# A change to a kernel

A Trainium2 kernel in raw Bass. Each change is traced through the code before it is run; then its result is given, and at the end why.

## The inputs

From the reference program:

~~~python
D_MODEL = 1024
BATCH = 1
SEQ = 512
DEPTH = 2
N_MIXERS = 2
N_NSA_LAYERS = (DEPTH + 1) // 2
N_HGRN_LAYERS = DEPTH // 2
NSA_HEADS = 16
NSA_KV_GROUPS = 4
NSA_GROUP_SIZE = NSA_HEADS // NSA_KV_GROUPS
NSA_HEAD_DIM = D_MODEL // NSA_HEADS
NSA_Q_DIM = NSA_HEADS * NSA_HEAD_DIM
NSA_KV_DIM = NSA_KV_GROUPS * NSA_HEAD_DIM
NSA_IN_DIM = NSA_Q_DIM + 6 * NSA_KV_DIM + 3 * NSA_HEADS
CMP_BLOCK = 32
CMP_STRIDE = 16
SEL_BLOCK = 64
N_SELECT = 8
WINDOW = 512
Q_BLOCK = 32
FORCED_SCORE = 1.0e4
REL_BUCKETS = 32
REL_MAX_DISTANCE = 1024
HGRN_EXPAND = 128
HGRN_HEADS = D_MODEL // HGRN_EXPAND
HGRN_KEY_DIM = HGRN_EXPAND
HGRN_VALUE_DIM = D_MODEL // HGRN_HEADS
HGRN_F_DIM = HGRN_HEADS * HGRN_KEY_DIM
HGRN_IN_DIM = 2 * HGRN_F_DIM + 2 * D_MODEL
HGRN_CHUNK = 32
MOE_GROUPS = 4
MOE_EXPERTS_PER_GROUP = 4
MOE_EXPERTS = MOE_GROUPS * MOE_EXPERTS_PER_GROUP
MOE_TOP_K = 2
MOE_FF = 512
MOE_ROW_BLOCK = 128
NORM_EPS = 1e-6
HEAD_DIM = 64
D_FF = 2752
A_HEADS = 6
A_WIDTH = 384
def setup_inputs(seed=0):
    out = dict(first_inputs(seed))
    for name, value in second_inputs(seed + 1).items():
        if name != "x":
            out[name + "_2"] = value
    return out
def setup_inputs(seed=0):
    import zlib
    import numpy as np
    out = dict(_drawn_inputs(seed))
    spreads = {}
    factors = {'norm_g': 3.33,
     'nsa_q_gain': 8.0,
     'nsa_k_gain': 8.0,
     'nsa_cmp_pe': 6.578,
     'hgrn_lower_bounds': 7.655,
     'hgrn_out_gain': 6.9,
     'ffn1_norm_2': 3.292,
     'rwkv_a0_2': 2.866,
     'rwkv_k_k_2': 8.0,
     'rwkv_k_a_2': 4.81,
     'rwkv_ln_w_2': 5.805,
     'rwkv_ln_b_2': 8.0,
     'rwkv_vres_mu_2': 44.427,
     'rwkv_v0_2': 67.989,
     'dsa_kv_norm_2': 8.0,
     'ffn2_norm_2': 4.671,
     'final_norm_2': 22.117}
    for name, (base, spread) in spreads.items():
        noise = np.random.default_rng([zlib.crc32(name.encode()), seed]).standard_normal(out[name].shape)
        drawn = base * np.exp(spread * noise) if base else spread * noise
        out[name] = jnp.asarray(drawn.astype(out[name].dtype))
    for name, factor in factors.items():
        out[name] = (out[name] * factor).astype(out[name].dtype)
    return out
~~~

## The kernel

This version passes the check below. Parts that the changes do not touch are left out, as marked.

~~~python
from contextlib import ExitStack
from itertools import chain
import numpy as np
import concourse.bass as bass
from concourse import mybir
ALU = mybir.AluOpType
ACT = mybir.ActivationFunctionType
F32 = mybir.dt.float32
F32R = mybir.dt.float32r
I32 = mybir.dt.int32
AX = mybir.AxisListType.X
NEG = -1.0e30
# ... lines 13 to 16 left out
ARENA = 26240
AEND = ARENA - 2048
NB = 23
NE = 16
# ... lines 21 to 51 left out
    def mark(self, *key):
        self.n += self.step
        if key:
            self.table[key] = self.n
        return self.sem, self.step
    def also(self, *key):
        self.table[key] = self.n
    def at(self, *key):
        return self.sem, self.table[key] if self.final else 0
# ... lines 61 to 63 left out
    def wait_ge(self, sem, value):
        if value > self.known.get(id(sem), 0):
            self.known[id(sem)] = value
            self.e.wait_ge(sem, value)
    def chain(self):
        self.wait_ge(self.sem, self.n)
# ... lines 70 to 83 left out
    def take(self, key, *ends):
        i = self.n % len(self.bufs)
        self.n += 1
        self.place[key], self.before_it[key], self.ends[i] = i, self.ends[i], ends
        return self.bufs[i]
    def buf(self, key):
        return self.bufs[self.place.get(key, 0)]
    def before(self, key):
        return [signal.at(*event) for signal, *event in self.before_it[key]]
# ... lines 93 to 97 left out
def by_pairs(x):
    return x.rearrange("p (b a) -> p a b", a=2)
def in_halves(x):
    return x.rearrange("p (a b) -> p a b", a=2)
# ... lines 102 to 114 left out
def build(nc, T, out):
    ctx = ExitStack()
    with ctx:
        def sb(name, shape, dt=F32):
            return ctx.enter_context(nc.sbuf_tensor(name, shape, dt))
        def sem(name):
            return ctx.enter_context(nc.semaphore(name))
        def both(name, n):
            with nc.sbuf_tensor(name, [128, n], F32) as a:
                pass
            return a, sb(name + "_r", [128, n], F32R)
        slot_bufs = [sb(f"slot{i}", [128, SLOT])[:, :] for i in range(NSLOT)]
        xT = sb("xT", [128, 8, 512])
# ... lines 128 to 130 left out
        small = sb("small", [128, NSMALL])
        const = sb("const", [128, NCONST])
        masks = sb("masks", [128, 7, 128], I32)
        modv = sb("modv", [128, 4, 24])
# ... lines 135 to 141 stand in the diff
        skew = nc.dram_tensor("skew", (16, 128 * 641), F32).ap()
        hrow = nc.dram_tensor("hrow", (512, 1024), F32).ap()
        yrow = [nc.dram_tensor(f"yrow{i}", (NG * 128, 1024), F32).ap() for i in range(2)]
        pe, act, dve, pool = (Engine(sem(f"{n}_done")) for n in ("pe", "act", "dve", "pool"))
        sp = Engine(sem("sp_none"))
# ... lines 147 to 165 left out
        slots = ring(list(zip(slot_bufs, weights_in)))
# ... lines 167 to 172 left out
            def take(self, key, *ends):
                return all_banks.take((self.stage, key), *ends)
            def buf(self, key):
                return all_banks.buf((self.stage, key))
            def before(self, key):
                return all_banks.before((self.stage, key))
# ... lines 179 to 201 left out
        def sm(name, a=0, b=None):
            o, w = SOFF[name]
            return small[:, o + a:o + (w if b is None else b)]
# ... lines 205 to 207 left out
        ident, ones, blk = cn("ident"), cn("ones"), cn("blk")
        eps, geps, ceps, qeps = tiny[:, 0:1], tiny[:, 1:2], tiny[:, 2:3], tiny[:, 3:4]
        cond, corners = tiny[:, 8:16], which[:, 0:1]
# ... lines 211 to 223 left out
        def tiles_job(src, kt=8, n=4):
            return (src, n * kt * 128, [(j * kt * 128 + k * 128, min(4, kt - k) * 128) for j in range(n)
                                        for k in range(0, kt, 4)])
        def halves_job(src, order=(1, 0)):
# ... lines 228 to 230 left out
        def fetch(s, key, src, cols, *ends):
            buf, arrived = slots.take(key, *ends)
            for end in slots.before(key):
                sp.wait_ge(*end)
            s.dma_start(buf[:, 0:cols], src).then_inc(*arrived.mark(*key))
# ... lines 236 to 246 left out
        def cut_hi(a, c, i):
# ... lines 248 to 251 left out
            src, arrived = slots.buf((c.name, "job", j))
            act.wait_ge(*arrived.at(c.name, "job", j))
# ... lines 254 to 256 left out
            a.activation(hi[:, 0:w], src[:, off:off + w], ACT.Copy).then_inc(*act.mark(c.name, "hi", i))
        def cut_lo(v, c, i):
# ... lines 259 to 262 left out
            src, _ = slots.buf((c.name, "job", j))
# ... lines 264 to 267 left out
        def lin3_pe(p, c, ps, pieces, name, count, rh, rl, end, kt=8, ready=None, first=0, stacked=False):
# ... lines 269 to 310 left out
        def tok3_pe(p, c, ps, pieces, name, width, rh, rl, end, ready=None):
# ... lines 312 to 344 left out
        def rms_act(a, name, ps, m, dst, bias=None, split=False):
# ... lines 346 to 360 left out
        def rms_dve(v, name, m, dst, gain, bias=None, lo=None):
# ... lines 362 to 364 left out
            def whole(k):
# ... lines 366 to 372 left out
                if lo is not None and bias is not None:
                    dve.chain()
                    v.tensor_scalar(b, b, bias[:, k:k + 1], None, ALU.add).then_inc(*dve.mark(name, "whole", k))
# ... lines 376 to 418 left out
        def norm_col_pe(p, m, ps):
# ... lines 420 to 427 left out
            t.then_inc(*pe.mark(n, "col"))
        def norm_col_act(a, m, ps):
            n = m.name
            act.wait_ge(*pe.at(n, "col"))
# ... lines 432 to 440 left out
        def norm_row_pe(p, m, ps):
# ... lines 442 to 446 left out
            p.matmul(bank, ones, m.diag.rearrange("p a b -> p (a b)"), start=True, stop=True, skip_group_check=True) \
                .then_inc(*pe.mark(n, "row"))
        def norm_row_act(a, m, ps):
            n = m.name
            act.wait_ge(*pe.at(n, "row"))
            a.activation(rs_row, ps.buf((n, "row")), ACT.Copy).then_inc(*act.mark(n, "row"))
        def group_pe(p, key, ps, mat, sq):
            bank = ps.take((*key, "ssq"), (act, *key, "root"))
            for e in ps.before((*key, "ssq")):
                pe.wait_ge(*e)
            pe.wait_ge(*act.at(*key, "sq"))
            p.matmul(bank[:, 0:sq.shape[-1]], mat, sq, start=True, stop=True, skip_group_check=True) \
                .then_inc(*pe.mark(*key, "ssq"))
        def group_act(a, key, ps, src, sq, rs, n):
            a.activation(sq, src, ACT.Square).then_inc(*act.mark(*key, "sq"))
# ... lines 462 to 464 left out
        def group_dve(v, key, dst, src, rs, gain):
# ... lines 466 to 468 left out
            if gain is None:
                v.tensor_tensor(dst, src, rs, ALU.mult).then_inc(*dve.mark(*key, "normed"))
            else:
                v.scalar_tensor_tensor(out=dst, in0=src, scalar=gain, in1=rs, op0=ALU.mult, op1=ALU.mult) \
                    .then_inc(*dve.mark(*key, "normed"))
        def factors_pe(p, bank, sq, count, at):
            for i in at:
                for t4 in range(4):
                    o = 2 * (t4 * count + i)
# ... lines 478 to 540 stand in the diff
        pre.slices = [(arena[:, 4096 + i * SLOT:4096 + (i + 1) * SLOT], weights_in[NSLOT + i]) for i in range(4)]
        ar = Arena(20480)
        pre.sq, pre.rs, pre.tmp = [ar.f(512), ar.f(512)], ar.f(512), [ar.f(512), ar.f(512)]
        arow = arena[:, ARENA - 1152:ARENA - 640]
        pre.rrow, pre.OH, pre.tbl = ar.f(640), ar.f(640), ar.f(16)
        pre.z = arena[:, 0:4096].rearrange("p (k t) -> p k t", k=8)
        pre.ps = Banks("pre")
        pre.cuts = None
        def pre_sp(s, cuts):
# ... lines 550 to 556 stand in the diff
            fetch_job(s, cuts, 1)
            for dst, src in ((small[:, EARLY:], T["small"][:, EARLY:]), (masks[:, :, :], T["masks"]),
                             (pre.OH[0:33, :], T["onehot"]), (pre.tbl[0:33, :], T["tbl"])):
                s.dma_start(dst, src).then_inc(*inputs_in.mark("all"))
# ... lines 561 to 572 left out
        def pre_row_pe(p):
            pe.wait_ge(*inputs_in.at("all"))
            for hf in range(2):
                bank = pre.ps.take(("row", hf), (dve, "pre", "row", hf))
                for e in pre.ps.before(("row", hf)):
                    pe.wait_ge(*e)
                p.matmul(bank[0:16, 0:320], pre.tbl[0:33, :], pre.OH[0:33, hf * 320:hf * 320 + 320], start=True,
                         stop=True, skip_group_check=True).then_inc(*pe.mark("pre", "row", hf))
        def pre_act(a, cuts):
            act.wait_ge(*consts_in.at("all"))
            act.wait_ge(*dve.at("pre", "consts"))
            a.activation(cond, sm("c"), ACT.Silu).then_inc(*act.mark("cond"))
            act.wait_ge(*x_in.at("all"))
            for k in range(8):
                if k > 1:
                    act.wait_ge(*pe.at("pre", "ssq", k - 2))
# ... lines 589 to 596 stand in the diff
            for k in range(8):
                act.wait_ge(*dve.at("pre", "z", k))
                a.activation(hTr[:, k, :], pre.z[:, k, :], ACT.Identity, scale=Acol[:, 0, k:k + 1], bias=modv[:, 0, k:k + 1]) \
                    .then_inc(*act.mark("pre", "h", k))
        def pre_dve(v, cuts, lo):
            v.memset(eps, 1e-6).then_inc(*dve.mark())
            v.memset(geps, 64e-5).then_inc(*dve.mark())
            v.memset(qeps, 64e-6).then_inc(*dve.mark())
# ... lines 605 to 611 stand in the diff
            dve.wait_ge(*act.at("pre", "root"))
            v.reciprocal(pre.rs, pre.rs).then_inc(*dve.mark())
# ... lines 614 to 621 stand in the diff
            def whole(k):
                if k > 1:
                    dve.wait_ge(*dve.at("pre", "lo", k - 2))
                v.tensor_scalar(pre.tmp[k % 2], pre.z[:, k, :], Acol[:, 0, k:k + 1], modv[:, 0, k:k + 1], ALU.mult, ALU.add) \
# ... lines 626 to 632 left out
        def pre_row_dve(v):
            for hf in range(2):
                dve.wait_ge(*pe.at("pre", "row", hf))
                v.tensor_copy(pre.rrow[0:16, hf * 320:hf * 320 + 320], pre.ps.buf(("row", hf))[0:16, 0:320]) \
                    .then_inc(*dve.mark("pre", "row", hf))
        nsa = Stage("nsa")
        ar = Arena()
        ar.at = 8192
        nsa.hl = Arena().r(8, 512)
        nsa.q = ar.f(8, 512)
        nsa.ks, nsa.kw = ar.f(2, 512), ar.f(2, 512)
        nsa.vt = ar.f(4, 512)
        nsa.gate = ar.f(4, 48)
        nsa.kcmp, nsa.vcmp = ar.f(2, 32), ar.f(2, 4, 64)
        nsa.hid = ar.f(4, 32)
        nsa.pev = ar.f(2)
        nsa.qr, nsa.qs, nsa.qneg = ar.f(8, 4, 2), ar.f(8, 4, 2), ar.f(8, 4, 2)
        mark = ar.at
        nsa.kcf, nsa.vcf = ar.f(1056), ar.f(1056)
        nsa.kc, nsa.vc = (x[:, 0:1024].rearrange("p (a b) -> p a b", a=2) for x in (nsa.kcf, nsa.vcf))
        nsa.raw = [[ar.f(512), ar.f(512)] for _ in range(2)]
        nsa.cmpw = ar.f(2, 32, 64)
        nsa.csq, nsa.crs = (nsa.kcf[:, i:i + 64].rearrange("p (a b) -> p a b", a=2) for i in (0, 64))
        nsa.cuts = Cuts("nsa", [tiles_job(T["nsa"][i]) for i in range(4)]
                        + [tiles_job(T["nsa"][5][:, 0:1024], n=1), rows_job(T["nsa"][4], 512)])
        nsa.ps = Banks("nsa")
        def bias_skew(s, side):
            sp.wait_ge(*bias_row_out.at("all"))
            s.dma_start(bass.AP(skew.tensor, 8 * side * 82048, [[82048, 8], [641, 128], [1, 640]]),
                        bass.AP(rdram.tensor, 8 * side * 640, [[640, 8], [0, 128], [1, 640]])).then_inc(*skewed[side].mark("all"))
        def bias_load(s, side):
            sp.wait_ge(*skewed[side].at("all"))
            s.dma_start(Rb[:, 8 - 8 * side:16 - 8 * side, :],
                        bass.AP(skew.tensor, 8 * side * 82048 + 127, [[640, 128], [82048, 8], [1, 512]])) \
                .then_inc(*bias_in[side].mark("all"))
        def nsa_norm(i):
            dst = (nsa.ks if i < 2 else nsa.kw)[:, i % 2, :] if i < 4 else nsa.q[:, i - 4, :]
            return dst, sm("k_gain", 1, 2) if i < 2 else sm("k_gain", 2, 3) if i < 4 else sm("q_gain")
        def nsa_proj_sp(s):
            fetch_job(s, nsa.cuts, 2)
            sp.wait_ge(*dve.at("pre", "row", 1))
            s.dma_start(rdram, pre.rrow[0:16, :]).then_inc(*bias_row_out.mark("all"))
# ... lines 675 to 677 left out
            sp.wait_ge(*dve.at("pre", "lo", 7))
            sp.wait_ge(*pe.at("ada col", 0, 0))
            s.dma_start(nsa.cmpw.rearrange("p a b c -> p (a b c)"), T["cmp1"]).then_inc(*cmp_in.mark("all"))
            for j in range(4, 6):
# ... lines 682 to 689 stand in the diff
                for e in nsa.ps.before(("q sums", i)):
# ... lines 691 to 708 stand in the diff
                    pe.wait_ge(*e)
                pe.wait_ge(*act.at("nsa", "hid", 1, 1))
                p.matmul(bank[:, 0:31], sm("w2k"), nsa.hid[:, aa, 0:31], start=True, stop=True, skip_group_check=True) \
                    .then_inc(*pe.mark("nsa", "kcmp", aa))
                bank = nsa.ps.take(("vcmp", aa), (dve, "nsa", "vcmp", aa))
                for e in nsa.ps.before(("vcmp", aa)):
                    pe.wait_ge(*e)
                for z in range(4):
                    half = z % 2
                    t = p.matmul(bank[32 * z:32 * z + 31, 0:64], nsa.hid[:, 2 + aa, 0:31], sm("w2v", half * 64, half * 64 + 64),
                                 start=True, stop=True, skip_group_check=True)
                t.then_inc(*pe.mark("nsa", "vcmp", aa))
            pieces = iter(range(len(nsa.cuts.pieces)))
            lin3_pe(p, nsa.cuts, nsa.ps, pieces, ("nsa", "raw"), 4, hTr, nsa.hl, lambda i: (act, "nsa", "raw", i),
                    ready=lambda k: dve.at("pre", "lo", k))
            pre_row_pe(p)
            for i in range(12):
                lin3_pe(p, nsa.cuts, nsa.ps, pieces, ("nsa", "proj", i), 1, hTr, nsa.hl,
                        lambda _: (act, "nsa", "norm", i, "sq"))
                if 0 < i < 5:
                    group_pe(p, ("nsa", "norm", i - 1), nsa.ps, blk, nsa.raw[(i - 1) % 2][0])
# ... lines 730 to 743 stand in the diff
            pe.wait_ge(*act.at("nsa", "sigmoid"))
            for t4 in range(4):
# ... lines 746 to 751 stand in the diff
            for i in range(4):
                cut_hi(a, c, 2 * i + 3)
                cut_hi(a, c, 2 * i + 4)
                act.wait_ge(*pe.at("nsa", "raw", i))
                a.activation(in_halves((nsa.kc if i < 2 else nsa.vc)[:, i % 2, :]), by_pairs(nsa.ps.buf(("nsa", "raw", i))),
                             ACT.Copy).then_inc(*act.mark("nsa", "raw", i))
            def squares(i):
                sq, bank = in_halves(nsa.raw[i % 2][0]), by_pairs(nsa.ps.buf(("nsa", "proj", i, 0)))
                act.wait_ge(*pe.at("nsa", "proj", i, 0))
                if i < 4:
                    a.activation(in_halves(nsa_norm(i)[0]), bank, ACT.Copy).then_inc(*act.mark())
                else:
                    a.activation(in_halves(nsa_norm(i)[0]), bank, ACT.Identity, scale=nsa_norm(i)[1]).then_inc(*act.mark())
# ... lines 765 to 767 left out
            def root(i):
                if i < 4:
# ... lines 770 to 773 left out
                    a.activation(rs, nsa.ps.buf(("nsa", "norm", i, "ssq")), ACT.Sqrt, scale=1.0 / 64, bias=eps) \
                        .then_inc(*act.mark("nsa", "norm", i, "root"))
                else:
                    act.wait_ge(*pe.at("nsa", "q sums", i))
                    a.activation(nsa.qr[:, i - 4].rearrange("p a b -> p (a b)"), nsa.ps.buf(("q sums", i))[:, 0:8], ACT.Sqrt,
                                 bias=qeps).then_inc(*act.mark("nsa", "q root", i))
            for i in range(12):
                cut_hi(a, c, 2 * i + 11)
                if i > 1:
                    root(i - 2)
                cut_hi(a, c, 2 * i + 12)
# ... lines 785 to 794 stand in the diff
            cut_hi(a, c, 35)
            for aa in range(2):
                act.wait_ge(*pe.at("nsa", "kcmp", aa))
                a.activation(nsa.kcmp[:, aa, 0:31], nsa.ps.buf(("kcmp", aa))[:, 0:31], ACT.Copy) \
                    .then_inc(*act.mark("nsa", "kcmp", aa))
            for aa in range(2):
# ... lines 801 to 814 stand in the diff
                act.wait_ge(*pe.at("nsa", "v"))
                a.activation(nsa.vt[:, t4, :], nsa.ps.buf(("nsa", "v", t4)), ACT.Copy).then_inc(*act.mark("nsa", "v", t4))
        def nsa_proj_dve(v):
            c = nsa.cuts
            dve.wait_ge(*inputs_in.at("all"))
            for buf, of in ((nsa.kcf, "pe_k"), (nsa.vcf, "pe_v")):
                v.tensor_copy(buf[:, 1024:1056], sm(of)).then_inc(*dve.mark())
# ... lines 822 to 826 left out
            def norm(i):
                dst, gain = nsa_norm(i)
                group_dve(v, ("nsa", "norm", i), dst, dst, nsa.raw[i % 2][1], gain)
            for i in range(12):
# ... lines 831 to 839 stand in the diff
            cut_lo(v, c, 35)
            for aa in range(2):
                dve.wait_ge(*pe.at("nsa", "vcmp", aa))
                dve.wait_ge(*dve.at("nsa", "vcmp zero"))
                for z in range(4):
                    zs = slice(32 * z, 32 * z + 31)
                    v.tensor_copy(nsa.vcmp[zs, aa, z, :], nsa.ps.buf(("vcmp", aa))[zs, 0:64]) \
                        .then_inc(*dve.mark("nsa", "vcmp", aa))
            cut_lo(v, c, 36)
# ... lines 849 to 862 stand in the diff
                dve.wait_ge(*pe.at("nsa", "v"))
                v.tensor_copy(nsa.vt[:, t4, :], nsa.ps.buf(("nsa", "v", t4))).then_inc(*dve.mark("nsa", "v", t4))
        ar.at = mark
        att = Stage("att")
        att.units = [(tile, qt) for tile in range(8) for qt in range(4)]
        att.raw, att.cmp = wbuf[:, 2048:2304], wbuf[:, 3840:4096]
        att.rows = [by_branch(x) for x in (wbuf[:, 2304:2816], wbuf[:, 2816:3840], ar.f(1536), ar.f(2048))]
        att.turned = [ar.f(1536), ar.f(2048)]
        att.st = [ar.f(24) for _ in range(4)]
        att.rooted = [wbuf[:, i * 1024:i * 1024 + 1024].rearrange("p (a b) -> p a b", a=2) for i in range(2)]
        att.ps = banks(0, 1, 2, 3, 4, 5)
        att.ada = banks(6)
        att.out = banks(7)
        att.lo = arena_r[:, 8192:12288].rearrange("p (k t) -> p k t", k=8)
# ... lines 877 to 881 left out
        def att_gates(tile, b):
            h = att_head(tile, 0)
            return nsa.gate[:, :, h * 3 + b:h * 3 + b + 13:12]
# ... lines 885 to 892 left out
        def att_turned(u):
# ... lines 894 to 899 stand in the diff
            def scores(u):
# ... lines 901 to 904 left out
                for b in (1, 2):
                    keys = nsa.ks if b == 1 else nsa.kw
                    for half, rows in enumerate(halves):
# ... lines 908 to 942 left out
            def values(u):
                tile, qt = att.units[u]
                if qt == 0:
                    att.out.take(tile, (dve, "att", "o lo", tile))
# ... lines 947 to 956 left out
                for b in (1, 2):
                    pe.wait_ge(*act.at("att", "turned", u, b if qt > 1 else 0, 1))
                    for k in range(qt + 1):
                        for half, rows in enumerate(halves):
# ... lines 961 to 965 left out
            n = len(att.units)
# ... lines 967 to 988 stand in the diff
                for half in range(2):
                    i = 2 * (b - 1) + half
                    act.wait_ge(*dve.at("att", "biased", u, b, half))
                    a.activation(pb[:, half], pb[:, half], ACT.Exp, scale=-1.0, bias=c[:, i:i + 1],
# ... lines 993 to 1018 left out
                    a.activation(hTr[:, tile, :], att.out.buf(tile), ACT.Copy).then_inc(*act.mark("att", "o hi", tile))
# ... lines 1020 to 1025 stand in the diff
                    exps(s, 1)
                if 0 <= t < n:
# ... lines 1028 to 1040 left out
                    cut_hi(a, cuts, 0)
                    cut_hi(a, cuts, 1)
# ... lines 1043 to 1056 stand in the diff
                pb, c = att.rows[qt][:, b - 1], att.st[qt]
                w = (qt + 1) * 128
# ... lines 1059 to 1069 left out
            def cmp_bias(u):
                tile = att.units[u][0]
                c = att.st[0]
                dve.wait_ge(*bias_in[tile // 4].at("all"))
# ... lines 1074 to 1096 left out
            def scale(u):
# ... lines 1098 to 1109 left out
                for b in (1, 2):
                    gates = att_gates(tile, b)[:, qt, :]
# ... lines 1112 to 1125 left out
                    dve.wait_ge(*act.at("att", "o hi", tile))
                    v.tensor_tensor(att.lo[:, tile, :], att.out.buf(tile), hTr[:, tile, :].bitcast(F32), ALU.subtract) \
                        .then_inc(*dve.mark("att", "o lo", tile))
            n = len(att.units)
# ... lines 1130 to 1135 stand in the diff
                    bias(s, 2)
                    if att.units[s][1] == 0:
# ... lines 1138 to 1140 left out
                if s == n:
                    cut_lo(v, cuts, 0)
# ... lines 1143 to 1153 stand in the diff
                pool.wait_ge(*bias_in[tile // 4].at("all"))
                pool.wait_ge(*act.at("nsa", "q root", tile + 4))
# ... lines 1156 to 1191 left out
        def res_dve(v, m, gate, moe):
            edge(dve, m.name)
            route_early_dve(v, moe)
            for i in range(8):
# ... lines 1196 to 1201 left out
                v.scalar_tensor_tensor(out=in_halves(xT[:, i, :]), in0=by_pairs(m.ps.buf((m.name, "out", i))),
                                       scalar=gate[:, i:i + 1],
                                       in1=in_halves(xT[:, i, :]), op0=ALU.mult, op1=ALU.add).then_inc(*dve.mark(m.name, "out", i))
# ... lines 1205 to 1270 left out
        def moe_sp(s, m):
            n = m.name
            def rows(*t4s):
                for t4 in t4s:
                    sp.wait_ge(*m.row_end(t4, 1))
                    s.dma_start(hrow[t4 * 128:t4 * 128 + 128, :], m.rows[:, t4, :]).then_inc(*tokens_out.mark(n, "all"))
            expert = {}
            def load(b, i):
                dst, arrived = m.w.take((b, i), (act, n, "hi", b, i, 3), (dve, n, "lo", b, i, 3))
                for e in m.w.before((b, i)):
                    sp.wait_ge(*e)
                which = bass.ds(expert[b] + NE * m.l, 1) if b in expert else slice(NE * m.l + b, NE * m.l + b + 1)
                src = T["moe"][which, i, :, :].rearrange("a p c -> (a p) c")
                s.dma_start(dst, src).then_inc(*arrived.mark(n, "w", b, i))
            def up(b):
                if b == NE:
                    sp.wait_ge(*dve.at(n, "experts"))
# ... lines 1288 to 1293 left out
            for i, ends in enumerate(slots.ends):
                for signal, *event in ends:
                    sp.wait_ge(*signal.at(*event))
                load(0, i)
            for eng in (pe, act, dve):
                sp.wait_ge(*eng.at(n, "cuts used"))
# ... lines 1300 to 1302 left out
            sp.wait_ge(*pe.at(n, "row", 3, 1))
            load(1, 1)
            sp.wait_ge(*pe.at(n, "x turned", 0, 1))
            sp.wait_ge(*tokens_out.at(n, "all"))
            sp.wait_ge(*gathered[1].at(n, 1))
# ... lines 1308 to 1312 left out
            for part in range(2):
                sp.wait_ge(*act.at(n, "hi", NB - 1, part, 3))
                sp.wait_ge(*dve.at(n, "lo", NB - 1, part, 3))
        def moe_hi(a, m, piece):
            n, (b, part, j) = m.name, piece
            src, arrived = m.w.buf((b, part))
# ... lines 1319 to 1323 left out
        def moe_lo(v, m, piece):
            n, (b, part, j) = m.name, piece
            src, _ = m.w.buf((b, part))
# ... lines 1327 to 1357 left out
        def moe_pe(p, m):
# ... lines 1359 to 1409 left out
            def index():
                bank = m.rps.take("index", (dve, n, "index"))
                for e in m.rps.before("index"):
                    pe.wait_ge(*e)
                pe.wait_ge(*dve.at(n, "one hot"))
                for i in range(8):
                    t = p.matmul(bank[:, 0:NB + 1], m.Lt[:, i, :], m.Rt[:, i, :], start=i == 0, stop=i == 7,
                                 skip_group_check=True)
                t.then_inc(*pe.mark(n, "index"))
# ... lines 1419 to 1933 left out
        hg.raw = Arena(2560).f(1024)
        ar = Arena(4 * 4096)
        hg.R0, hg.rows = ar.f(2, 8, 128), ar.f(2, 8, 128)
# ... lines 1937 to 1939 left out
        hg.after, hg.diag1 = hg.places[:, 0:128], hg.places[:, 288:320]
# ... lines 1941 to 1951 left out
        hg.ps = Banks("hgrn")
# ... lines 1953 to 1957 left out
        hg.cuts.next = hg.out
# ... lines 1959 to 2055 left out
        def hg_proj_act(a):
# ... lines 2057 to 2062 left out
            for k in range(8):
                act.wait_ge(*dve.at("hgrn", "whole", k))
                a.activation(hTr[:, k, :], hg_tmp(k), ACT.Identity,
                             bias=modv[:, 2, k:k + 1]).then_inc(*act.mark("hgrn", "x hi", k))
# ... lines 2067 to 2488 left out
                v.tensor_copy(hg.ss[:, 4 * h:4 * h + 4], hg.misc.buf(("sums", h))[:, 0:4]).then_inc(*dve.mark("hgrn", "sums", h))
# ... lines 2490 to 2681 left out
                    v.tensor_tensor(in_halves(sg), by_pairs(bank), in_halves(rs_row), ALU.mult).then_inc(*dve.mark(n, "gate", part, f))
# ... lines 2683 to 2718 left out
        def mix_plan(l):
# ... lines 2720 to 2763 left out
            early, late = slot_bufs[1], slot_bufs[0]
# ... lines 2765 to 2885 left out
        def mix_proj_act(a, m):
            n, c = m.name, m.cuts
            side = index_act(a, m)
            for s in range(len(m.order) + 2):
                first, second = mix_cuts(m, s)
# ... lines 2891 to 2939 left out
        def mix_proj_dve(v, m):
            n, c = m.name, m.cuts
            side = index_dve(v, m)
            def scaled(i):
                if i is None:
                    for t4 in range(4):
                        dve.wait_ge(*act.at(n, "tok", t4))
                        col = rs_col[:, t4:t4 + 1]
# ... lines 2948 to 2952 left out
                dst, bank, row = in_halves(m.dsts[i]), by_pairs(m.ps.buf((n, "proj", i))), in_halves(rs_row)
# ... lines 2954 to 2971 left out
            for s in range(len(m.order) + 3):
                first, second = mix_cuts(m, s)
# ... lines 2974 to 3003 left out
        def ret_pe(p, m):
            n = m.name
            for z in range(4):
# ... lines 3007 to 3009 left out
                src = m.rq[:, z, :] if z < 2 else m.rk[:, z - 2, :]
# ... lines 3011 to 3351 left out
            def take(key, *end):
                bank = ps.take(key, *end)
                for e in ps.before(key):
                    pe.wait_ge(*e)
                return bank
# ... lines 3357 to 3405 left out
        def rwkv_in_act(a, m):
# ... lines 3407 to 3414 left out
            for i in range(3):
                for j, dst in ((1, m.a), (0, m.lw), (2, m.g)):
# ... lines 3417 to 3420 left out
                    else:
                        a.activation(dst[:, i, :], bank, ACT.Sigmoid,
                                     bias=sm(("w0", "a0")[j], 3 * l + i, 3 * l + i + 1)).then_inc(*act.mark(n, "lora", i, j))
# ... lines 3424 to 3436 left out
            for i in range(3):
                a.activation(m.kt[i], m.a[:, i, :], ACT.Identity, scale=sm("ka", 3 * l + i, 3 * l + i + 1),
                             bias=m.omk[:, i:i + 1]).then_inc(*act.mark(n, "kt", i))
# ... lines 3440 to 3531 left out
            def take(what, end):
                bank = [m.cps.take((what, i, r), end(r)) for r in range(2)]
                for r in range(2):
                    for e in m.cps.before((what, i, r)):
                        pe.wait_ge(*e)
                return bank
# ... lines 3538 to 3661 left out
            def take(key, *end):
                bank = ps.take(key, *end)
                for e in ps.before(key):
                    pe.wait_ge(*e)
                return bank
# ... lines 3667 to 3920 left out
        def mix_out_sp(s, m, c):
            for j, name in enumerate((" chunks", " rwkv norm")):
                for eng in (pe, act, dve):
                    sp.wait_ge(*eng.at("edge", m.name + name))
# ... lines 3925 to 3928 left out
        fin.ps = Banks("fin")
# ... lines 3930 to 3935 left out
        def fin_dve(v):
            norm_col_dve(v, fin.norm)
            dve.wait_ge(*act.at("fin norm", "row"))
# ... lines 3939 to 3941 left out
        def fin_sp(s):
            for k in range(8):
                sp.wait_ge(*dve.at("fin", k))
                s.dma_start(out[:, k, :], fin.o[:, k, :]).then_inc(*result_out.mark("all"))
            sp.wait_ge(*result_out.at("all"))
# ... lines 3947 to 3954 left out
        for l in range(2):
            ffns[l][0].cuts.next = mixes[l].cuts
            mixes[l].out.next, mixes[l].after = ffns[l][1].cuts, ffns[l][1].norm
        ffns[0][1].cuts.next = ffns[1][0].cuts
# ... lines 3959 to 3966 stand in the diff
            moe_sp(s, moes[1])
            for l in range(2):
                fetch_job(s, ffns[l][0].cuts, 0)
                if l == 0:
                    sp.wait_ge(*combined[7].at("moe1"))
# ... lines 3972 to 4138 left out
def lay_out(a):
# ... lines 4140 to 4151 left out
    out["nsa"] = np.concatenate([_tiles(w[:, cols], 4),
                                 _halved(_rows(np.concatenate([w[:, 1792:2048], w[:, 2304:2560]], axis=1))),
                                 _tiles(_pad(w[:, 2560:2608], 512), 4)], axis=0)
    cw = a["nsa_cmp_w1"][0].reshape(2, 32, 64, 64)
    out["cmp1"] = np.tile(cw.transpose(2, 0, 1, 3).reshape(64, 4096), (2, 1))
# ... lines 4157 to 4179 left out
    for l in range(2):
# ... lines 4181 to 4183 left out
        extra = a["rwkv_vres_w_in_2"][0] if l else np.zeros((1024, 16), f)
# ... lines 4185 to 4224 left out
def kernel(**inputs):
# ... lines 4226 to 4230 left out
    T = {k[3:]: nc.dram_tensor(k, v.shape, mybir.dt.from_np(v.dtype), kind="ExternalInput").ap()
# ... lines 4232 to 4237 left out
~~~

## The check

Each version is built for the chip and then run in the instruction-level simulator with its race detector on. The run must end, and the outputs must be finite and agree with the reference within bounds. A version can fail by a data race, a semaphore race, a deadlock, NaN or inf, wrong values, a read of memory that it has not written, or a refusal by the build. The simulator fills memory that was never written with NaN and refuses most reads of bytes that still belong to an earlier tile.

## Change 1, to the kernel above

~~~diff
--- before.py
+++ after.py
@@ -135,7 +135,7 @@
         Acol = sb("Acol", [128, 4, 8])
         tiny = sb("tiny", [128, 64])
         condz = sb("condz", [128, 8, 63])[:, :, :]
-        which = sb("which", [128, 32])[:, 0:6]
+        which = sb("which", [128, 32])[:, 0:20]
         arena, arena_r = both("arena", ARENA)
         psum = [ctx.enter_context(nc.psum_tensor(f"ps{i}", [128, 512], F32)) for i in range(8)]
         rdram = nc.dram_tensor("rdram", (16, 640), F32).ap()
@@ -478,63 +478,47 @@
                     t = p.matmul(bank[:, o:o + 2], sq(i)[:, t4 * 128:t4 * 128 + 128], blk[:, 0:128:64], start=True, stop=True,
                                  skip_group_check=True)
             return t
-        adas = [[(0, sl) for sl in range(4)], [(0, 4), (0, 5)]] + [[(j, sl) for sl in range(6)] for j in range(1, 4)]
-        early, late = adas[0:1], adas[1:]
-        def ada_pe(p, ps, groups):
-            for group in groups:
-                n, (j, at) = len(group), group[0]
-                bank = ps.take(("ada", j, at), (act, "ada row", j, at))
-                for e in ps.before(("ada", j, at)):
-                    pe.wait_ge(*e)
-                for s, (j, sl) in enumerate(group):
-                    src, arrived = slots.buf(("ada", j, sl)) if group in late else pre.slices[sl]
-                    w = src.rearrange("p (k c) -> p k c", k=8)
-                    pe.wait_ge(*arrived.at("ada", j, sl))
-                    pe.wait_ge(*dve.at("cond"))
-                    for k in range(8):
-                        c = k % 4 * 32
-                        t = p.matmul(bank[c:c + 32, :], condz[:, k, 31 - s:63 - s], w[:, k, :], start=k < 4 and s == 0,
-                                     stop=k > 3 and s == n - 1, skip_group_check=True)
-                    t.then_inc(*pe.mark("ada", j, sl))
-                    yield
-                    yield
-                    if s < n - 1:
-                        yield
-                bank = ps.take(("ada col", j, at), (dve, "ada", j, at))
-                for e in ps.before(("ada col", j, at)):
-                    pe.wait_ge(*e)
-                pe.wait_ge(*act.at("ada row", j, at))
-                for m in range(4):
-                    t = p.matmul(bank[:, m:m + 4 * n - 3:4], arow[:, m * 128:m * 128 + 128], which[:, 0:n], start=True,
-                                 stop=True, skip_group_check=True)
-                t.then_inc(*pe.mark("ada col", j, at))
+        early, late = [(0, sl) for sl in range(4)], [(0, 4), (0, 5)] + [(j, sl) for j in range(1, 4) for sl in range(6)]
+        def ada_pe(p, ps, group):
+            n, first = len(group), group[0]
+            bank = ps.take(("ada", *first), (act, "ada row", *first))
+            for e in ps.before(("ada", *first)):
+                pe.wait_ge(*e)
+            for s, (j, sl) in enumerate(group):
+                src, arrived = slots.buf(("ada", j, sl)) if group is late else pre.slices[sl]
+                w = src.rearrange("p (k c) -> p k c", k=8)
+                pe.wait_ge(*arrived.at("ada", j, sl))
+                pe.wait_ge(*dve.at("cond"))
+                for k in range(8):
+                    c = k % 4 * 32
+                    t = p.matmul(bank[c:c + 32, :], condz[:, k, 31 - s:63 - s], w[:, k, :], start=k < 4 and s == 0,
+                                 stop=k > 3 and s == n - 1, skip_group_check=True)
+                t.then_inc(*pe.mark("ada", j, sl))
                 yield
-        def ada_act(a, ps, groups):
-            for group in groups:
-                i, (j, at) = adas.index(group), group[0]
-                for _ in range(3 * len(group) - 2):
-                    yield
-                act.wait_ge(*pe.at("ada", *group[-1]))
-                if i:
-                    act.wait_ge(*pe.at("ada col", *adas[i - 1][0]))
-                a.activation(arow, ps.buf(("ada", j, at)), ACT.Copy).then_inc(*act.mark("ada row", j, at))
-                yield
-                yield
-        def ada_dve(v, ps, groups):
-            for group in groups:
-                n, (j, at) = len(group), group[0]
-                for _ in range(3 * n - 1):
-                    yield
-                dve.wait_ge(*pe.at("ada col", j, at))
-                v.tensor_tensor(modv[:, j, at * 4:at * 4 + 4 * n], ps.buf(("ada col", j, at))[:, 0:4 * n],
-                                sm("ada_b", j * 24 + at * 4, j * 24 + at * 4 + 4 * n), ALU.add) \
-                    .then_inc(*dve.mark("ada", j, at))
-                if (j, 3) in group:
-                    dve.chain()
-                    v.scalar_tensor_tensor(out=Acol[:, j, :], in0=modv[:, j, 8:16], scalar=1.0,
-                                           in1=sm("norm_g", 8 * j, 8 * j + 8), op0=ALU.add, op1=ALU.mult) \
-                        .then_inc(*dve.mark("ada all", j))
-                yield
+            bank = ps.take(("ada col", *first), (dve, "ada", *first))
+            for e in ps.before(("ada col", *first)):
+                pe.wait_ge(*e)
+            pe.wait_ge(*act.at("ada row", *first))
+            for m in range(4):
+                t = p.matmul(bank[:, m:m + 4 * n - 3:4], arow[:, m * 128:m * 128 + 128], which[:, 0:n], start=True,
+                             stop=True, skip_group_check=True)
+            t.then_inc(*pe.mark("ada col", *first))
+        def ada_act(a, ps, group):
+            first = group[0]
+            act.wait_ge(*pe.at("ada", *group[-1]))
+            if group is late:
+                act.wait_ge(*pe.at("ada col", *early[0]))
+            a.activation(arow, ps.buf(("ada", *first)), ACT.Copy).then_inc(*act.mark("ada row", *first))
+        def ada_dve(v, ps, group):
+            first, n = group[0], 4 * len(group)
+            at = first[0] * 24 + first[1] * 4
+            dve.wait_ge(*pe.at("ada col", *first))
+            v.tensor_tensor(modv.rearrange("p a b -> p (a b)")[:, at:at + n], ps.buf(("ada col", *first))[:, 0:n],
+                            sm("ada_b", at, at + n), ALU.add).then_inc(*dve.mark("ada", *first))
+            dve.chain()
+            for j in (range(1, 4) if group is late else range(1)):
+                v.scalar_tensor_tensor(out=Acol[:, j, :], in0=modv[:, j, 8:16], scalar=1.0, in1=sm("norm_g", 8 * j, 8 * j + 8),
+                                       op0=ALU.add, op1=ALU.mult).then_inc(*dve.mark("ada all", j))
         pre = Stage("pre")
         ar = Arena()
         Rb = ar.f(16, 512)
@@ -550,7 +534,7 @@
             s.dma_start(small[:, 0:EARLY], T["small"][:, 0:EARLY]).then_inc(*consts_in.mark("all"))
             s.dma_start(const[:, :], T["const"]).then_inc(*consts_in.mark("all"))
             s.dma_start(xT[:, :, :], T["x"]).then_inc(*x_in.mark("all"))
-            for j, sl in chain(*early):
+            for j, sl in early:
                 dst, arrived = pre.slices[sl]
                 s.dma_start(dst, T["ada"][j * 6 + sl]).then_inc(*arrived.mark("ada", j, sl))
             fetch_job(s, cuts, 0)
@@ -589,8 +573,7 @@
                 a.activation(pre.sq[k % 2], xT[:, k, :], ACT.Square).then_inc(*act.mark("pre", "sq", k))
             act.wait_ge(*pe.at("pre", "ssq", 7))
             a.activation(pre.rs, pre.ps.buf("ssq"), ACT.Sqrt, scale=1.0 / 1024, bias=eps).then_inc(*act.mark("pre", "root"))
-            for _ in ada_act(a, pre.ps, early):
-                pass
+            ada_act(a, pre.ps, early)
             for i in range(3):
                 cut_hi(a, cuts, i)
             act.wait_ge(*dve.at("ada all", 0))
@@ -605,7 +588,7 @@
             v.memset(ceps, -1.0e20).then_inc(*dve.mark("pre", "consts"))
             v.memset(condz, 0.0).then_inc(*dve.mark())
             dve.wait_ge(*consts_in.at("all"))
-            v.tensor_reduce(which, ident.rearrange("p (a s) -> p s a", a=4)[:, 0:6, :], AX, ALU.add).then_inc(*dve.mark())
+            v.tensor_reduce(which, ident.rearrange("p (a s) -> p s a", a=4)[:, 0:20, :], AX, ALU.add).then_inc(*dve.mark())
             dve.chain()
             dve.wait_ge(*act.at("cond"))
             v.tensor_copy(condz[:, :, 31], cond).then_inc(*dve.mark("cond"))
@@ -614,8 +597,7 @@
             dve.chain()
             for k in range(8):
                 v.tensor_tensor(pre.z[:, k, :], xT[:, k, :], pre.rs, ALU.mult).then_inc(*dve.mark("pre", "z", k))
-            for _ in ada_dve(v, pre.ps, early):
-                pass
+            ada_dve(v, pre.ps, early)
             for i in range(3):
                 cut_lo(v, cuts, i)
             dve.chain()
@@ -682,8 +664,6 @@
                 fetch_job(s, nsa.cuts, j)
             sp.wait_ge(*pe.at("nsa", "raw", 0))
             bias_load(s, 0)
-            sp.wait_ge(*pe.at("nsa", "v"))
-            bias_load(s, 1)
         def nsa_proj_pe(p):
             def q_sums(i):
                 bank = nsa.ps.take(("q sums", i), (act, "nsa", "q root", i))
@@ -691,18 +671,19 @@
                     pe.wait_ge(*e)
                 pe.wait_ge(*act.at("nsa", "norm", i, "sq"))
                 factors_pe(p, bank, lambda _: nsa.raw[i % 2][0], 1, (0,)).then_inc(*pe.mark("nsa", "q sums", i))
-            def compress(side):
-                buf = (nsa.kcf, nsa.vcf)[side]
-                bank = nsa.ps.take(("cmp1", side), (act, "nsa", "hid", side, 1))
-                for e in nsa.ps.before(("cmp1", side)):
-                    pe.wait_ge(*e)
+            def compress():
+                for half in range(2):
+                    nsa.ps.take(("cmp1", half), (act, "nsa", "hid", 1, 1))
+                    for e in nsa.ps.before(("cmp1", half)):
+                        pe.wait_ge(*e)
                 pe.wait_ge(*cmp_in.at("all"))
                 pe.wait_ge(*act.at("nsa", "raw", 3))
-                for j in range(32):
-                    for rows in (slice(0, 64), slice(64, 128)):
-                        t = p.matmul(bank[rows, 0:65], nsa.cmpw[rows, side, j, :], buf[rows, j:j + 1025:16], start=j == 0,
-                                     stop=j == 31, skip_group_check=True)
-                t.then_inc(*pe.mark("nsa", "cmp1", side))
+                for side, buf in enumerate((nsa.kcf, nsa.vcf)):
+                    for j in range(32):
+                        for half, rows in enumerate((slice(0, 64), slice(64, 128))):
+                            t = p.matmul(nsa.ps.buf(("cmp1", half))[rows, side * 128:side * 128 + 65], nsa.cmpw[rows, side, j, :],
+                                         buf[rows, j:j + 1025:16], start=j == 0, stop=j == 31, skip_group_check=True)
+                t.then_inc(*pe.mark("nsa", "cmp1"))
             def compressed(aa):
                 bank = nsa.ps.take(("kcmp", aa), (act, "nsa", "kcmp", aa))
                 for e in nsa.ps.before(("kcmp", aa)):
@@ -730,14 +711,11 @@
                 elif i:
                     q_sums(i - 1)
                 if i == 9:
-                    for side in range(2):
-                        compress(side)
+                    compress()
             for aa in range(2):
                 compressed(aa)
             q_sums(11)
             lin3_pe(p, nsa.cuts, nsa.ps, pieces, ("nsa", "gates"), 1, hTr, nsa.hl, lambda _: (act, "nsa", "sigmoid"))
-            for aa in range(2):
-                group_pe(p, ("nsa", "cnorm", aa), nsa.ps, blk, nsa.csq[:, aa, 0:31])
             bank = nsa.ps.take("gates", (dve, "nsa", "gates"))
             for e in nsa.ps.before("gates"):
                 pe.wait_ge(*e)
@@ -746,6 +724,8 @@
                 t = p.transpose(bank[:, t4 * 48:t4 * 48 + 48], nsa.raw[0][0][0:48, t4 * 128:t4 * 128 + 128],
                                 ident[0:48, 0:48])
             t.then_inc(*pe.mark("nsa", "gates turned"))
+            for aa in range(2):
+                group_pe(p, ("nsa", "cnorm", aa), nsa.ps, blk, nsa.csq[:, aa, 0:31])
             tok3_pe(p, nsa.cuts, nsa.ps, pieces, ("nsa", "v"), 512, hTr, nsa.hl, lambda t4: (act if t4 > 1 else dve, "nsa", "v", t4))
         def nsa_proj_act(a):
             c = nsa.cuts
@@ -785,10 +765,11 @@
                 if i == 10:
                     for side in range(2):
                         act.wait_ge(*dve.at("nsa", "pev", side))
-                        for aa in range(2):
-                            a.activation(nsa.hid[:, side * 2 + aa, 0:31],
-                                         nsa.ps.buf(("cmp1", side))[:, aa * 32:aa * 32 + 31], ACT.Silu,
-                                         bias=nsa.pev[:, side:side + 1]).then_inc(*act.mark("nsa", "hid", side, aa))
+                        for half, rows in enumerate((slice(0, 64), slice(64, 128))):
+                            at = side * 128
+                            a.activation(nsa.hid[rows, side * 2:side * 2 + 2, 0:31],
+                                         nsa.ps.buf(("cmp1", half))[rows, at:at + 64].rearrange("p (a b) -> p a b", a=2)[:, :, 0:31],
+                                         ACT.Silu, bias=nsa.pev[rows, side:side + 1]).then_inc(*act.mark("nsa", "hid", side, half))
                 squares(i)
             root(10)
             root(11)
@@ -801,14 +782,14 @@
                 act.wait_ge(*act.at("nsa", "kcmp", aa))
                 a.activation(nsa.csq[:, aa, 0:31], nsa.kcmp[:, aa, 0:31], ACT.Square).then_inc(*act.mark("nsa", "cnorm", aa, "sq"))
             cut_hi(a, c, 36)
+            act.wait_ge(*pe.at("nsa", "gates", 0))
+            act.wait_ge(*pe.at("nsa", "q sums", 10))
+            a.activation(in_halves(nsa.raw[0][0][0:48, :]), by_pairs(nsa.ps.buf(("nsa", "gates", 0))[0:48, :]),
+                         ACT.Sigmoid).then_inc(*act.mark("nsa", "sigmoid"))
             for aa in range(2):
                 act.wait_ge(*pe.at("nsa", "cnorm", aa, "ssq"))
                 a.activation(nsa.crs[:, aa, 0:31], nsa.ps.buf(("nsa", "cnorm", aa, "ssq"))[:, 0:31], ACT.Sqrt, scale=1.0 / 64,
                              bias=eps).then_inc(*act.mark("nsa", "cnorm", aa, "root"))
-            act.wait_ge(*pe.at("nsa", "gates", 0))
-            act.wait_ge(*pe.at("nsa", "q sums", 10))
-            a.activation(in_halves(nsa.raw[0][0][0:48, :]), by_pairs(nsa.ps.buf(("nsa", "gates", 0))[0:48, :]),
-                         ACT.Sigmoid).then_inc(*act.mark("nsa", "sigmoid"))
             for i in range(8):
                 cut_hi(a, c, 37 + i)
             for t4 in range(2, 4):
@@ -831,9 +812,11 @@
                 cut_lo(v, c, 2 * i + 11)
                 if i == 10:
                     for side in range(2):
-                        dve.wait_ge(*pe.at("nsa", "cmp1", side))
-                        v.tensor_copy(nsa.pev[:, side:side + 1], nsa.ps.buf(("cmp1", side))[:, 64:65]) \
-                            .then_inc(*dve.mark("nsa", "pev", side))
+                        dve.wait_ge(*pe.at("nsa", "cmp1"))
+                        for half, rows in enumerate((slice(0, 64), slice(64, 128))):
+                            at = side * 128 + 64
+                            v.tensor_copy(nsa.pev[rows, side:side + 1], nsa.ps.buf(("cmp1", half))[rows, at:at + 1]) \
+                                .then_inc(*dve.mark("nsa", "pev", side))
                 cut_lo(v, c, 2 * i + 12)
                 if 1 < i < 6:
                     norm(i - 2)
@@ -849,14 +832,14 @@
             dve.wait_ge(*act.at("nsa", "q root", 11))
             x, y, z = (x.rearrange("p a b c -> p (a b c)") for x in (nsa.qr, nsa.qs, nsa.qneg))
             v.reciprocal(y, x).then_inc(*dve.mark("nsa", "q scale"))
+            dve.wait_ge(*pe.at("nsa", "gates turned"))
+            v.tensor_copy(nsa.gate, nsa.ps.buf("gates")[:, 0:192].rearrange("p (a b) -> p a b", a=4)) \
+                .then_inc(*dve.mark("nsa", "gates"))
             for aa in range(2):
                 kc0 = nsa.kcmp[:, aa, 0:31]
                 group_dve(v, ("nsa", "cnorm", aa), kc0, kc0, nsa.crs[:, aa, 0:31], sm("k_gain", 0, 1))
             dve.wait_ge(*dve.at("nsa", "q scale"))
             v.tensor_scalar(z, y, -1.0, None, ALU.mult).then_inc(*dve.mark("nsa", "q factor"))
-            dve.wait_ge(*pe.at("nsa", "gates turned"))
-            v.tensor_copy(nsa.gate, nsa.ps.buf("gates")[:, 0:192].rearrange("p (a b) -> p a b", a=4)) \
-                .then_inc(*dve.mark("nsa", "gates"))
             for i in range(8):
                 cut_lo(v, c, 37 + i)
             for t4 in range(2):
@@ -894,6 +877,7 @@
             qt = att.units[u][1]
             n = 4 * (qt + 1) * 128
             return by_branch(att.turned[qt % 2][:, 0:n] if qt else att.turned[0][:, 256:256 + n])
+        att.slices = [1 + 2 * i + i // 2 for i in range(10)]
         def att_pe(p):
             edge(pe, "att")
             extra = ada_pe(p, att.ada, late)
@@ -967,22 +951,16 @@
             for s in range(n + 3):
                 if s < n:
                     scores(s)
-                if s == 1:
-                    next(extra)
-                elif s == 2:
-                    for _ in range(3):
-                        next(extra)
                 if 0 <= s - 2 < n:
                     turn(s - 2)
+                if s in att.slices or s == n - 3:
+                    next(extra, None)
+                    if s < n - 3:
+                        next(extra)
                 if 0 <= s - 3:
-                    next(extra, None)
-                    next(extra, None)
                     values(s - 3)
-            for _ in extra:
-                pass
         def att_act(a, cuts):
             edge(act, "att")
-            extra = ada_act(a, att.ada, late)
             def exps(u, b):
                 qt = att.units[u][1]
                 pb, c = att.rows[qt][:, b - 1], att.st[qt]
@@ -1020,6 +998,8 @@
             n = len(att.units)
             for s in range(n + 4):
                 t = s - 2
+                if s == n - 4:
+                    ada_act(a, att.ada, late)
                 if 0 <= s - 4:
                     output(s - 4)
                 if s < n:
@@ -1043,14 +1023,8 @@
                 elif s == n + 1:
                     act.wait_ge(*dve.at("att", "biased", n - 2, 2, 1))
                     cut_hi(a, cuts, 2)
-                if 0 <= s - 3 < n:
-                    for _ in range(2 if s > 3 else 6):
-                        next(extra, None)
-            for _ in extra:
-                pass
         def att_dve(v, cuts):
             edge(dve, "att")
-            extra = ada_dve(v, att.ada, late)
             v.memset(att.raw, NEG).then_inc(*dve.mark("att", "masked"))
             def bias(u, b):
                 tile, qt = att.units[u]
@@ -1130,6 +1104,8 @@
             for s in range(n + 4):
                 if s < n:
                     bias(s, 1)
+                if s == n - 2:
+                    ada_dve(v, att.ada, late)
                 if 0 <= s - 4:
                     output(s - 4)
                 if s < n:
@@ -1143,11 +1119,6 @@
                     cut_lo(v, cuts, 1)
                 elif s == n + 1:
                     cut_lo(v, cuts, 2)
-                if 0 <= s - 3 < n:
-                    for _ in range(2 if s > 3 else 6):
-                        next(extra, None)
-            for _ in extra:
-                pass
         def att_pool(g):
             edge(pool, "att")
             for u, (tile, qt) in enumerate(att.units):
@@ -3959,8 +3930,11 @@
         def sync_program(s):
             pre_sp(s, nsa.cuts)
             nsa_proj_sp(s)
-            for j, sl in chain(*late):
+            for i, (j, sl) in enumerate(late):
                 fetch(s, ("ada", j, sl), T["ada"][j * 6 + sl], SLOT, (pe, "ada", j, sl))
+                if i == 1:
+                    sp.wait_ge(*pe.at("nsa", "v"))
+                    bias_load(s, 1)
             fetch_jobs(s, nsa_res.cuts)
             moe_sp(s, moes[0])
             hg_sp(s)
~~~

### Trace

1. Hunks in order.
- `which` widens to `[:, 0:20]` of a `[128, 32]` tensor.
- `ada_*`: `late` becomes one group of 20 slices, with one row bank, one column bank and one `arow` copy; it writes `modv` flat and `Acol[:, 1..3]`.
- `pre_sp`, `pre_act`, `pre_dve`: call forms change; the reduce writes 20 columns.
- `nsa_proj_sp` loses `bias_load(s, 1)`.
- `compress`: banks `("cmp1", half)` replace `("cmp1", side)`; one mark `("nsa", "cmp1")`.
- PE: `cnorm` `group_pe` moves after the gate transposes. ACT: Silu per half; sigmoid moves before the `cnorm` roots. DVE: `pev` per half; gate copy moves before `group_dve`.
- `att.slices` and new places for `ada_pe`, `ada_act`, `ada_dve`.
- `sync_program`: `bias_load(s, 1)` follows the fetch with `i == 1`.

2. `which`. `ident` viewed as `p s a` with s = 32 and cut to 20 gives `which[p, s] = 1` where p mod 32 = s; all 20 columns are written. `corners = which[:, 0:1]` keeps its value.

3. Row bank. For s = 19, `condz[:, k, 12:44]` lies inside 63 columns and `cond` sits at position 19, so slice s lands on row c + s. `start=k < 4 and s == 0` opens each quadrant c = 0, 32, 64, 96 once. The Trainium skill ("PSUM — Partial Sum Buffer") states that a first matmul clears the bits of its bank only in the quadrants it writes. `att.ada = banks(6)` has no other printed user during attention, so the 20 slices accumulate.

4. Column bank. n = 20 gives `bank[:, m:m + 77:4]`; m = 3 gives columns 3 to 79, 20 of them, column 4s + m. `start=True` for each m clears bits only and nothing accumulates. In `ada_dve`, `at` = 16 and n = 80, so `modv` flat 16:96 of 96. Slice (j, sl) has s = 2 + 6(j − 1) + sl, and 16 + 4s = 24j + 4sl, the old place. Early writes 0:16. `dve.chain()` orders the `Acol` writes behind the add.

5. PE generator count. `att.slices` = 1, 3, 6, 8, 11, 13, 16, 18, 21, 23, and n = 32. Each runs two `next`, so 20 slices are issued by s = 23. At s = 29 `next(extra, None)` runs the column part to the end, and `s < n - 3` is false. The count is exact.

6. Cycle among PE, ACT, DVE? ACT at s = 28 waits for `("ada", 3, 5)`, marked at PE step 23, which lies before `scores(28)`. PE at step 29 waits for `"ada row"` (ACT step 28), both as the `before` of the bank-6 retake and explicitly. DVE at step 30 waits for `"ada col"` (PE step 29, after `scores(29)` and `turn(27)`); `turn(27)` needs DVE work on unit 27, earlier than step 30 unless the omitted lines lag three steps. `arow` is rewritten after `pe.at("ada col", 0, 0)`. No printed cycle.

7. SP. `fetch` waits for a slot's previous user. Fetches 0 and 1 depend on `nsa.cuts` jobs or each other at worst (one slot is excluded, as `slot_bufs[1]` exists), so they need only projection-stage events. `bias_load(s, 1)` keeps its wait `pe.at("nsa", "v")`, and is read from tile 4 (s = 16) under `bias_in[tile // 4]`. It writes `Rb[:, 0:8]`, arena 0:4096, where `nsa.hl` lay; the kept wait covers PE's reads. Later fetches wait for PE slice marks that precede step 16 or do not need side 1 before it is issued. `skewed[1]` is marked in omitted lines.

8. Late `modv` timing. The old code wrote `modv[:, 0, 16:24]` early in attention; the new write comes at DVE step 30. `res_dve` is on DVE behind `edge(dve, m.name)`, after `att_dve`. Removed marks: `("ada", j, 0)` for j = 1..3 on DVE and `("ada col", j, 0)`, `("ada row", j, 0)`. The printed waits use `("ada col", 0, 0)` and `("ada all", 0)`, which remain. Omitted readers cannot be checked.

9. `compress` matmuls. Half h writes its own bank, partitions 64h to 64h + 63, columns 0:65 then 128:193. Moving operand `j:j + 1025:16` gives 65 columns, the last 1024 + j ≤ 1055. Side 1's `start` at j = 0 clears the bits of side 0, whose 32 matmuls were issued earlier; data stays, and matmuls complete in program order (same page, engine instructions section). The two row tiles now target different banks. Waits on `cmp_in` and `("nsa", "raw", 3)` remain.

10. Do ACT and DVE meet in one bank? This is the new layout's risk. DVE order at i = 10: side 0 half 0 (bank A, col 64), side 0 half 1 (bank B), side 1 half 0 (bank A, col 192, rows 0:64), side 1 half 1 (bank B). In the old code ACT read bank `side` after `pev side`, while DVE's next copy read the other bank. Now ACT waits for `dve.at("nsa", "pev", 0)`, the table's last value for that key, which is the second copy. It then runs the Silu on bank A rows 0:64, columns 0:64, and on bank B rows 64:128. DVE's third copy reads bank A rows 0:64 and its fourth reads bank B rows 64:128, the same quadrants.

11. Is there a line that orders them? ACT's wait on `pev 1` comes only before the side-1 Silus. DVE's only wait in that loop is `pe.at("nsa", "cmp1")`, already met. DVE does not wait on ACT between the second and third copies; the hunk prints this loop whole. The PSUM page states that ScalarE and VectorE reads of one bank and quadrant collide, reads against reads and disjoint columns included. So Silu (side 0, half 0) is unordered with copy three, and Silu (side 0, half 1) with copy four. This is a PSUM bank conflict with no semaphore between.

12. Release of both banks: `(act, "nsa", "hid", 1, 1)` is the last Silu, after `pev 1`, so all readers are done. `hid` rows are all written; `pe.wait_ge(*act.at("nsa", "hid", 1, 1))` covers the count.

13. Reordered gates. PE: gates matmuls, transposes (wait `sigmoid`), `cnorm ssq` (wait `sq`). ACT: `sq`, sigmoid (wait `gates 0`), roots (wait `ssq`). No cycle. Sigmoid writes `raw[0][0]`, which `q sums 10` read, and keeps that wait. The `gates` bank retake waits for an end several takes back; with an eight-bank ring those ends are ACT events before sigmoid or DVE `vcmp`, which precede the gate copy. The ring size is in omitted lines. DVE's gate copy needs only `gates turned`.

14. Weighing. Indices, values, counts and waits close in steps 2 to 9, 12 and 13. The one open fault is in steps 10 and 11: the missing order is in the program on every schedule, during the NSA projection, before attention. It gives no wrong bytes in a read-only sense, so the forecast depends on the race detector counting an unordered ACT and DVE read pair of one bank and quadrant; the Trainium skill does not say what the detector does, but the check names PSUM bank conflicts among data races. Forecast: a data race on the `("cmp1", half)` banks.

Verdict before the run: it fails with a data race (chance of passing: 30 in 100).

### Result

The version failed with a data race.

~~~text
PsumBankConflict: PSUM bank conflict (core 0): Activation READ(ps2) and the earlier DVE READ(ps2) both use PSUM bank 2, partitions 0-31, and nothing orders them: the earlier instruction is DVE instruction #82 and engine Activation is only synchronized with DVE instructions through #81.
Prior Instruction I-29589 : DVE TensorCopy out=[dt.float32@arena_set+17281:[[26240, 64], [1, 1]]] in=[dt.float32@ps2_set+192:[[512, 64], [1, 1]]]  update:S[dve_done]++1
Current Instruction I-23559 : ACT Activation wait:S[dve_done]>=81 out=[dt.float32@arena_set+17152:[[26240, 64], [32, 2], [1, 31]]] in=[dt.float32@ps2_set:[[512, 64], [32, 2], [1, 31]], dt.float32@arena_set+17280:[[26240, 64], [1, 1]], 1, 0] func=ActivationFunctionType.Silu  update:S[act_done]++1
~~~

## Trying a fix

Steps 10 and 11 found this. DVE #82 is the third `pev` copy, reading `ps2` column 192; the Activation is the side 0, half 0 Silu, whose wait reaches only #81. All Silus must follow `pev` 1, which covers both shared banks.

~~~diff
--- before.py
+++ after.py
@@ -764,6 +764,6 @@
                 cut_hi(a, c, 2 * i + 12)
                 if i == 10:
+                    act.wait_ge(*dve.at("nsa", "pev", 1))
                     for side in range(2):
-                        act.wait_ge(*dve.at("nsa", "pev", side))
                         for half, rows in enumerate((slice(0, 64), slice(64, 128))):
                             at = side * 128
~~~

The last value of `pev` 1 is the fourth copy, so both banks are free of DVE reads before the first Silu. The four copies wait only for `cmp1`, never for a Silu, so no cycle arises. Bank release stays at `hid` 1, 1, and no semaphore count changes. The remaining risk is a later fault in the regrouped `ada` work, whose `modv` readers and bank 6 users lie partly in left-out lines; the printed parts close. Chance of passing: 80 in 100.

The patched version passed the check.

The pass confirms that waiting for `pev` 1 closes the reported pair; the patched version was not run on a chip. The patch cures the fault. "All Silus must follow `pev` 1" is too strong: a half 0 Silu needs only the third copy. What is given up is its overlap with the fourth copy, which reads the other bank. The shared banks of the change stay. The `ada` doubt rested on left-out lines.

## Why change 1 failed

The deciding rule comes from the Trainium skill, "PSUM — Partial Sum Buffer": two engines may not access one bank and quadrant at once, reads against reads and disjoint columns included. In the kernel before the change each side had its own bank, which DVE read once, before ACT's wait passed.

By that page a chip is harmed too whenever the reads overlap: it raises `PSUM_COLLISION` and readers mostly get wrong data (not run).

The trace in hindsight. The forecast of the trace was right, by the right cause: steps 10 and 11 named the reported pair.

Step 14 has two false phrases. One is "gives no wrong bytes in a read-only sense"; the PSUM page says colliding readers mostly get wrong data. The other is that "the check names PSUM bank conflicts among data races"; the check as printed names a data race and does not mention PSUM banks. Its doubt is settled: the detector counts an unordered ACT and DVE read pair.

The second pair of step 11, Silu (side 0, half 1) against copy four, is not in the message; the wait in the patched version orders it too.

Steps 6, 7, 8 and 13 rested on left-out lines. The patched version keeps that code and passes, which settles them for the simulator only.

To carry over. When a change regroups which data shares a PSUM bank, list each engine's reads and writes by bank and quadrant. Check that waits order every pair of accesses by two engines to one bank and quadrant, in one direction or the other, even where both only read and the columns differ.
